# A change to a kernel

A Trainium2 kernel in Tile. Each change is traced through the code before it is run; then its result is given, and at the end why.

## The inputs

From the reference program:

~~~python
D_MODEL = 1024
BATCH = 1
SEQ = 256
DEPTH = 2
HEAD_DIM = 64
N_MIXERS = 2
DSW_GROUPS = ((128, 1), (512, 4), (2048, 16))
DSW_N_GROUPS = len(DSW_GROUPS)
DSW_HEADS_PER_GROUP = D_MODEL // (2 * HEAD_DIM)
DSW_HEADS = DSW_N_GROUPS * DSW_HEADS_PER_GROUP
DSW_OUT_WIDTH = DSW_HEADS_PER_GROUP * HEAD_DIM
MOBA_HEADS = D_MODEL // HEAD_DIM
MOBA_BLOCK = 256
MOBA_TOPK = 3
MOBA_Q_CHUNK = 32
D_FF = 4 * D_MODEL
REL_BUCKETS = 32
REL_MAX_DISTANCE = 2048
BIAS_HEADS = max(DSW_HEADS, MOBA_HEADS)
N_A_LAYERS = (DEPTH + 1) // 2
N_B_LAYERS = DEPTH // 2
EPS = 1e-6
NEG = -1e30
SCALE = HEAD_DIM ** -0.5
N_META = 16
N_Q_HEADS = 8
N_KV_HEADS = 2
GROUP = N_Q_HEADS // N_KV_HEADS
ATTN_WIDTH = N_Q_HEADS * HEAD_DIM
KV_WIDTH = N_KV_HEADS * HEAD_DIM
WINDOW = 128
BLOCK = 128
CONV_CH = D_MODEL // 2
CONV_WIDTH = 31
N_BUCKETS = 32
MAX_DISTANCE = 128
D_FF_2 = 2816
N_EXPERTS = 8
TOP_K = 2
D_EXPERT = 1408
N_DENSE = (DEPTH + 1) // 2
N_MOE = DEPTH // 2
ALPHA = (2 * DEPTH) ** 0.25
def setup_inputs(seed=0):
    out = dict(first_inputs(seed))
    for name, value in second_inputs(seed + 1).items():
        if name != "x":
            out[name + "_2"] = value
    return out
def setup_inputs(seed=0):
    import zlib
    import numpy as np
    out = dict(_drawn_inputs(seed))
    spreads = {}
    factors = {'norm_mix': 3.956,
     'a_q_gain': 8.0,
     'a_k_gain': 8.0,
     'b_q_gain': 8.0,
     'b_k_gain': 8.0,
     'conv_b_2': 4.421,
     'conv_ln_g_2': 6.049,
     'conv_ln_b_2': 8.0,
     'sinks_2': 8.0,
     'rel_bias_2': 2.677}
    for name, (base, spread) in spreads.items():
        noise = np.random.default_rng([zlib.crc32(name.encode()), seed]).standard_normal(out[name].shape)
        drawn = base * np.exp(spread * noise) if base else spread * noise
        out[name] = __import__('jax').numpy.asarray(drawn.astype(out[name].dtype))
    for name, factor in factors.items():
        out[name] = (out[name] * factor).astype(out[name].dtype)
    return out
~~~

## The kernel

This version passes the check below. Parts that the changes do not touch are left out, as marked.

~~~python
import math
from contextlib import ExitStack
import numpy as np
import concourse.bass as bass
import concourse.tile as tile
from concourse import mybir
from concourse._compat import with_exitstack
from concourse.masks import make_identity
import concourse._compat as _compat
def _warn_once_fixed(msg, *args, **kwargs):
    kwargs.pop("level", None)
    pass
_compat.warn_once_per_call_stack = _warn_once_fixed
_compat.log.warn_once_per_call_stack = _warn_once_fixed
try:
    import concourse.bass as _b
    _b.log.warn_once_per_call_stack = _warn_once_fixed
except Exception:
    pass
F = mybir.dt.float32
FR = mybir.dt.float32r
BF = mybir.dt.bfloat16
I32 = mybir.dt.int32
U32 = mybir.dt.uint32
AF = mybir.ActivationFunctionType
OP = mybir.AluOpType
AX = mybir.AxisListType
D = 1024
S = 256
M = 16
L = M + S
HD = 64
NEG = -1e30
ALPHA = 4 ** 0.25
KF = 0.703952253
KT = 4
CW = 512
PT = 2
RAWB = 5
RAWB2 = 3
HB = 5
SUMLAG = 5
RLAG = 3
SLACK = -2.0
CLAG = 4
VL = 383
RATE = 2
NLAG = 4
AHEAD = -1.0
# ... lines 50 to 55 stand in the diff
ER = (1, 1)
LS2 = 1
def _bucket(d, most):
    n = np.maximum(d, 0)
    nf = np.maximum(n, 1).astype(np.float32)
    large = 16 + (np.log(nf / np.float32(16)) / np.float32(math.log(most / 16))
                  * np.float32(16)).astype(np.int32)
    return np.where(n < 16, n, np.minimum(large, 31))
def distance_tables():
    d = 255 - np.arange(VL)
    def hot(dist, most, ok):
        t = np.zeros((33, len(dist)), np.float32)
        i = np.arange(len(dist))
        t[_bucket(dist, most)[ok], i[ok]] = 1.0
        t[32, ~ok] = 1.0
        return t
    dm = 271 - np.arange(271)
    dd = 15 - np.arange(31)
    return np.concatenate([
        hot(d, 2048, (d >= 0) & (d <= 128)),
        hot(d, 2048, (d >= 0) & (d % 4 == 0)),
        hot(d, 2048, (d >= 0) & (d % 16 == 0)),
        hot(d, 2048, d >= 0),
        hot(d, 128, (d >= 0) & (d < 128)),
        hot(dm, 128, dm >= 0),
        hot(dd, 128, dd >= 0),
    ], axis=1)
class Metered:
    def __init__(self, engine, cost):
        self.engine, self.cost, self.time = engine, cost, 0.0
    def __getattr__(self, name):
        f = getattr(self.engine, name)
        def call(*a, **k):
            self.time += self.cost(name, a, k)
            return f(*a, **k)
        return call
def _elements(t):
    return int(np.prod(t.shape[1:]))
def _product_cost(name, a, k):
    moving = k["rhs"] if "rhs" in k else a[1]
    return _elements(moving) * (4 if moving.dtype == F else 1) / 2400
def _vector_cost(name, a, k):
    ts = [t for t in list(a) + list(k.values()) if hasattr(t, "shape")]
    return max(0.2, (0.13 if name == "scalar_tensor_tensor" else 0.08) + max(map(_elements, ts)) / 960)
class Weights:
    def __init__(self, nc, vector, tensor, pool, parts):
        self.nc, self.vector, self.tensor, self.parts = nc, vector, tensor, parts
        self.dma, self.due = 0.0, {}
        self.rings = [(pool, RAWB, [])]
        self.plan, self.raw, self.hl = [], {}, {}
        self.loaded = self.split = self.piece = self.used = self.live = 0
    def add(self, w, rows, c0, cols, width=CW, whole=False):
        for c in range(c0, c0 + cols, width):
            cw = min(width, c0 + cols - c)
            kg = KT * CW // width
            for k in range(0, rows // 128, kg):
                self.plan.append((w, k, min(kg, rows // 128 - k), c, cw, whole))
    def free(self, i):
        return self.used > i if self.plan[i][5] else self.split > i
    def load(self):
        while self.loaded < len(self.plan):
            ring = [r for r in self.rings if len(r[2]) < r[1] or self.free(r[2][-r[1]])]
            if not ring:
                return
            pool, bufs, held = ring[-1]
            w, k, kt, c, cw, _ = self.plan[self.loaded]
            t = pool.tile([128, KT * CW], F, name="raw", bufs=bufs)
            t = t[:, :kt * cw].rearrange("p (k c) -> p k c", c=cw)
            v = w.rearrange("(k p) c -> p k c", p=128)[:, k:k + kt, c:c + cw]
            self.nc.sync.dma_start(t, v)
            self.dma = max(self.dma, self.tensor.time) + kt * cw / 700
            self.due[self.loaded] = self.dma + 2
            self.raw[self.loaded] = t
            held.append(self.loaded)
            self.loaded += 1
    def step(self):
        self.load()
        i = self.split
        if i >= self.loaded or (self.live >= HB and not self.plan[i][5]):
            return False
# ... lines 136 to 150 left out
        self.vector.tensor_tensor(lo, r, hi.bitcast(F), op=OP.subtract)
# ... lines 152 to 179 left out
def two_stacks_kernel(ctx: ExitStack, tc: tile.TileContext, tables,
# ... lines 181 to 192 left out
    psum = ctx.enter_context(tc.tile_pool(name="psum", bufs=1, space=bass.MemoryType.PSUM))
# ... lines 194 to 247 left out
    def since(*key, lag=1):
        return key in marks and clock[0] - marks[key] >= lag
# ... lines 250 to 287 left out
    def later(f, n=1):
        pend.append((clock[0] + n, f))
# ... lines 290 to 292 left out
    def every(g, n=1):
        later(lambda: next(g, "end") == "end" or every(g, n), n)
# ... lines 295 to 305 left out
    def wstat_rows(w, rows, X, ready, evac):
        nk = rows // 128
        acc = [psum.tile([128, 512], F, name="acc", bufs=4) for _ in range(4)]
# ... lines 309 to 323 left out
    def wstat(w, rows, c0, cols, X, n, evac, nt=1, fine=0):
        nk = rows // 128
        for c in range(c0, c0 + cols, CW):
            acc = {}
            for k in range(0, nk, KT):
                kt, cw, ws = weights[0].get(w, k, c)
                sub = 1 if (c - c0) // CW < fine else kt
                for j0 in range(0, kt, sub):
                    for m in range(cw // 128):
                        if k + j0 == 0:
                            acc[m] = psum.tile([128, 512], F, name="acc", bufs=4)
# ... lines 335 to 344 left out
    def xstat(w, rows, c, X, toks, evac, nt=1):
        acc = {}
        nk = rows // 128
        for k in range(0, nk, KT):
            kt, cw, ws = weights[0].get(w, k, c)
            for tt in range(toks):
                if k == 0:
                    acc[tt] = psum.tile([128, 512], F, name="acc", bufs=4)
                o = acc[tt][:, :cw]
                ts = slice(tt * 128, tt * 128 + 128)
                for j in range(kt):
                    xh, xl = X(k + j)
                    hi, lo = ws[j]
                    T.matmul(o, lhsT=xh[:, ts], rhs=hi, start=(k + j == 0), stop=False)
                    T.matmul(o, lhsT=xh[:, ts], rhs=lo, start=False, stop=False)
                    T.matmul(o, lhsT=xl[:, ts], rhs=hi, start=False, stop=(k + j == nk - 1))
                    if toks == 1 and j == 1 and kt > 2:
                        tick(nt)
                if k + kt == nk:
                    evac(tt, o)
                if tt == toks - 1:
                    weights[0].done()
                tick(nt)
    ident = consts.tile([128, 128], F, name="ident")
    make_identity(nc, ident)
    h = state.tile([128, 8, L], F, name="h")
    pool = ctx.enter_context(ExitStack())
    p1 = pool.enter_context(tc.tile_pool(name="p1", bufs=1))
    xin = p1.tile([128, 2, 1536], F, name="v")[:, :, :D]
    for t in range(2):
        nc.sync.dma_start(xin[:, t], x[0, t * 128:t * 128 + 128])
    pa, pg = (p1.tile([128, 512], F, name="zn", bufs=3)[:n, :128] for n in (32, 4))
    A.dma_start(pa[0:16], norm_mix.rearrange("l (k p) -> (l k) p", p=128))
    A.dma_start(pa[16:32], norm_ffn.rearrange("l (k p) -> (l k) p", p=128))
    W.load()
    for i, gn in enumerate((a_q_gain, a_k_gain, b_q_gain, b_k_gain)):
        A.dma_start(pg[i:i + 1].rearrange("o (s d) -> o s d", s=2),
                    bass.AP(tensor=gn.tensor, offset=gn.offset, ap=[[64, 1], [0, 2], [1, 64]]))
    rel1 = consts.tile([33, 24], F, name="rel1")
    G.dma_start(rel1[0:32], rel_bias)
    rel2 = consts.tile([33, 8], F, name="rel2")
    G.dma_start(rel2[0:32], rel_bias_2)
    iot = consts.tile([128, 128], F, name="iot")
    G.iota(iot, pattern=[[1, 128]], base=0, channel_multiplier=0, allow_small_or_imprecise_dtypes=True)
    before = consts.tile([128, 128], BF, name="before")
    G.memset(before, 1.0)
    G.affine_select(before, before, pattern=[[1, 128]], compare_op=OP.is_gt, fill=0.0, base=0, channel_multiplier=-1)
    ones = consts.tile([128, 128], BF, name="ones")
    G.memset(ones, 1.0)
    identr = consts.tile([128, 128], FR, name="identr")
    onesd = consts.tile([128, 128], F, name="onesd")
    onesc = consts.tile([128, 128], F, name="onesc")
    par = consts.tile([128, 36], F, name="par")
    def turn_rows(src, o, n):
        p = psum.tile([128, 512], F, name="st", bufs=3)
        T.transpose(p[:, :n], src, ident[:n, :n])
        V.tensor_copy(par[:, o:o + n], p[:, :n])
    def first_consts():
        V.memset(rel1[32:33], NEG)
        V.memset(rel2[32:33], NEG)
        V.memset(onesd, 1.0 / D)
        V.memset(onesc, 1.0 / 512)
        V.tensor_copy(identr, ident)
        turn_rows(pg, 32, 4)
    scr = {}
    Lg0 = p1.tile([128, 8, 3, 384], F, name="Lg")
    hots = [(rel1, 0, 8, 0, VL), (rel1, 8, 8, VL, VL), (rel1, 16, 8, 2 * VL, VL), (rel1, 0, 16, 3 * VL, VL),
            (rel2, 0, 8, 4 * VL, VL), (rel2, 0, 8, 5 * VL, 271), (rel2, 0, 8, 5 * VL + 271, 31)]
    nc.sync.dma_start(Lg0[:33, 0:5, 2, :VL], tables[:, :5 * VL].rearrange("p (i n) -> p i n", n=VL))
    for i in (5, 6):
        nc.sync.dma_start(Lg0[:33, i, 2, :hots[i][4]], tables[:, hots[i][3]:hots[i][3] + hots[i][4]])
    mt = p1.tile([128, 4, S], F, name="Ohi").rearrange("p k t -> p (k t)")[:M]
    scratch = p1.tile([128, 4, S], F, name="Olo").rearrange("p k t -> p (k t)")
    pb = scratch[:104, 0:128]
    dwr = scratch[:124, 128:384].rearrange("p (l c) -> p l c", l=2)
    rt = scratch[:, 384:448].rearrange("p (k e) -> p k e", k=8)
    parb = consts.tile([128, 104 + 248], F, name="parb")
    sinkb = consts.tile([128, 16], F, name="sinkb")
    rg = consts.tile([128, 8, 9], F, name="rg")
    rsum = consts.tile([128, 2, 8], F, name="rsum")
    for i, (a, n) in enumerate(((emb_ln_g, 8), (emb_ln_b, 8), (ln1_g, 16), (ln1_b, 16), (ln2_g, 16), (ln2_b, 16))):
        r0 = (0, 8, 16, 32, 48, 64)[i]
        v = a.rearrange("(k p) -> k p", p=128) if i < 2 else a.rearrange("l (k p) -> (l k) p", p=128)
        nc.sync.dma_start(pb[r0:r0 + n], v)
    for i, a in enumerate((conv_b, conv_ln_g, conv_ln_b)):
        nc.sync.dma_start(pb[80 + 8 * i:88 + 8 * i], a.rearrange("l (k p) -> (l k) p", p=128))
    for l in range(2):
        nc.sync.dma_start(dwr[:, l], conv_dw[l].rearrange("j (k p) -> (j k) p", p=128))
    nc.sync.dma_start(sinkb, bass.AP(tensor=sinks.tensor, offset=sinks.offset, ap=[[0, 128], [1, 16]]))
# ... lines 434 to 444 stand in the diff
            if i < 3:
                mark("bias", i)
                G.dma_start(Lg0[:, :, i, 0:128], skew(i, 0, 8, 128, 128))
                G.dma_start(Lg0[:, :, i, 128:384], skew(i, 0, 8, 0, 256))
            yield
    def skew(i, h0, nh, off, n, rows=128):
        a = scr[i][:]
        w = a.ap[0][0]
        return bass.AP(tensor=a.tensor, offset=a.offset + h0 * w + off, ap=[[1, rows], [w, nh], [1, n]])
    Lm = consts.tile([128, 17], F, name="Lm")
    def meta_bias():
        a = scr[6][:]
        w = a.ap[0][0]
        for g in range(2):
            for pr in range(2):
                r0, h0 = 64 * g + 32 * pr, 4 * g + pr
                G.dma_start(Lm[r0:r0 + 32, 1:17], bass.AP(
                    tensor=a.tensor, offset=a.offset + h0 * w, ap=[[2 * w, 2], [1, 16], [1, 16]]))
                G.dma_start(Lm[r0:r0 + 32, 0:1], bass.AP(
                    tensor=sinks.tensor, offset=sinks.offset + h0, ap=[[2, 2], [0, 16], [1, 1]]))
    def late_params():
        meta_bias()
        p = psum.tile([128, 512], F, name="st", bufs=3)
        T.transpose(p[:, :104], pb, ident[:104, :104])
        for l in range(2):
            T.transpose(p[:, 104 + 124 * l:228 + 124 * l], dwr[:, l], ident[:124, :124])
        V.tensor_copy(parb, p[:, :352])
        yield
        V.memset(rg[:, :, 8:9], 1.0 / D)
        V.tensor_tensor(rg[:, :, 0:8], rt, parb[:, 24:32, None].to_broadcast([128, 8, 8]), op=OP.mult)
        V.tensor_tensor(rt, rt, parb[:, 40:48, None].to_broadcast([128, 8, 8]), op=OP.mult)
        V.tensor_reduce(rsum[:, 0], rg[:, :, 0:8].rearrange("p k e -> p e k"), AX.X, OP.add)
        V.tensor_reduce(rsum[:, 1], rt.rearrange("p k e -> p e k"), AX.X, OP.add)
        yield
        p = psum.tile([128, 512], F, name="st", bufs=3)
        T.matmul(p[:, :16], lhsT=onesd, rhs=rsum, start=True, stop=True)
        V.tensor_scalar(rsum, p[:, :16].rearrange("p (t e) -> p t e", t=2), float(D), None, op0=OP.mult)
        yield
        p = psum.tile([128, 512], F, name="st", bufs=3)
        for k in range(8):
            T.transpose(p[:, k * M:k * M + M], mt[:, k * 128:k * 128 + 128], ident[:M, :M])
        V.tensor_copy(h[:, :, 0:M], p[:, :8 * M].rearrange("p (k t) -> p k t", k=8))
        mark("setup")
        yield
    def temp(n):
        return work.tile([128, L], F, name="tmp", bufs=6)[:, :n]
    def split_into(hi, lo, src):
        A.activation(hi, src, AF.Copy)
        V.tensor_tensor(lo, src, hi.bitcast(F), op=OP.subtract)
    def rsqrt_steps(xt, y, a):
        V.tensor_scalar(y.bitcast(I32), xt.bitcast(I32), -0.5, float(0x5f1ffff9), op0=OP.mult, op1=OP.add)
        s, c = -1.0, 2.38924456
        for i in range(3):
            V.tensor_tensor(a, y, y, op=OP.mult)
            yield
            V.scalar_tensor_tensor(a, a, s, xt, op0=OP.mult, op1=OP.mult)
            yield
            V.scalar_tensor_tensor(y, a, c, y, op0=OP.add, op1=OP.mult)
            yield
            s, c = -0.5 * KF * KF, 1.5
    def rsqrt(xt, y, a):
        for _ in rsqrt_steps(xt, y, a):
            pass
    def falling(a):
        d = [list(i) for i in a.ap]
        st, n = d[-1]
        return bass.AP(tensor=a.tensor, offset=a.offset + st * (n - 1), ap=d[:-1] + [[-st, n]])
    flip = [0]
    def copy_out(o, i):
        flip[0] ^= 1
        if flip[0]:
            A.activation(o, i, AF.Copy)
        else:
            V.tensor_copy(o, i)
    def new_x():
        return (state.tile([128, 8, L + 2], FR, name="xhi"), state.tile([128, 8, L + 2], FR, name="xlo"))
    def sel_x(xt, a, b):
        return lambda k: (xt[0][:, k, a:b], xt[1][:, k, a:b])
    class Rms:
        def __init__(self, g0):
            self.g0 = g0
            self.x = new_x()
            self.sum = state.tile([128, L], F, name="sum2")[:, :S]
        def add(self, k):
            self.take(k)
            self.square(k)
        def take(self, k):
            g = par[:, self.g0 + k:self.g0 + k + 1]
            hk = h[:, k, M:]
            hi, lo = self.x[0][:, k, M:L], self.x[1][:, k, M:L]
            A.activation(hi, hk, AF.Copy, scale=g)
            V.scalar_tensor_tensor(lo, hk, g, hi.bitcast(F), op0=OP.mult, op1=OP.subtract)
        def square(self, k):
            hk = h[:, k, M:]
            if k == 0:
                A.activation(self.sum, hk, AF.Square)
            else:
                sq = temp(S)
                A.activation(sq, hk, AF.Square)
                V.tensor_tensor(self.sum, self.sum, sq, op=OP.add)
        def end(self):
            p = psum.tile([128, 512], F, name="st", bufs=3)
            T.matmul(p[:, :S], lhsT=onesd, rhs=self.sum, start=True, stop=True)
            self.ms = state.tile([128, L], F, name="sum1")[:, :S]
            V.tensor_scalar(self.ms, p[:, :S], 1e-6, None, op0=OP.add)
        def token_major(self):
            p = psum.tile([128, 512], F, name="st", bufs=3)
            for t in range(2):
                T.transpose(p[:, t * 128:t * 128 + 128], self.ms[:, t * 128:t * 128 + 128], ident)
            xt = work.tile([128, 2], F, name="msxt", bufs=1)
            V.tensor_copy(xt, p.rearrange("p (t c) -> p t c", c=128)[:, 0:2, 0])
            self.e = work.tile([128, 2], F, name="mse", bufs=1)
            V.tensor_scalar(self.e, xt, 1e-6, None, op0=OP.mult)
            y = work.tile([128, 2], F, name="msy", bufs=1)
            rsqrt(xt, y, work.tile([128, 2], F, name="msa", bufs=1))
            self.r = work.tile([128, 2], F, name="msr", bufs=1)
            V.tensor_scalar(self.r, y, KF, None, op0=OP.mult)
        def squared(self):
            y, a = (state.tile([128, L], F, name=nm)[:, :S] for nm in ("rstd", "sum2"))
            yield from rsqrt_steps(self.ms, y, a)
            self.r2 = state.tile([128, L], F, name="mean")[:, :S]
            V.scalar_tensor_tensor(self.r2, y, KF * KF, y, op0=OP.mult, op1=OP.mult)
    def centre(beta, c0):
# ... lines 568 to 575 left out
        p = psum.tile([128, 512], F, name="st", bufs=3)
# ... lines 577 to 585 left out
    class Norm:
# ... lines 587 to 595 left out
        def evac(self, m, acc):
            assert since("centred", lag=0)
# ... lines 598 to 602 left out
        def add(self, k):
# ... lines 604 to 606 left out
            A.activation(hi, hk, AF.Copy, scale=g)
            V.scalar_tensor_tensor(lo, hk, g, hi.bitcast(F), op0=OP.mult, op1=OP.subtract)
            later(lambda: self.sums(k), SUMLAG)
        def sums(self, k):
            hk = self.hk(k)
            if k == 0:
                self.s1, self.s2 = (state.tile([128, L], F, name=nm)[:, :self.n] for nm in ("sum1", "sum2"))
                A.activation(self.s2, hk, AF.Square)
            else:
                sq = temp(self.n)
                A.activation(sq, hk, AF.Square)
                V.tensor_tensor(self.s1, h[:, 0, self.c0:] if k == 1 else self.s1, hk, op=OP.add)
                V.tensor_tensor(self.s2, self.s2, sq, op=OP.add)
        def end(self):
            n = self.n
            p = psum.tile([128, 512], F, name="st", bufs=3)
            T.matmul(p[:, :n], lhsT=onesd, rhs=self.s1, start=True, stop=True)
            q = psum.tile([128, 512], F, name="st", bufs=3)
            T.matmul(q[:, :n], lhsT=onesd, rhs=self.s2, start=True, stop=True)
            self.mean = state.tile([128, L], F, name="mean")[:, :n]
            self.y = state.tile([128, L], F, name="rstd")[:, :n]
            msq = temp(n)
            A.activation(msq, p[:, :n], AF.Square)
            A.activation(self.mean, p[:, :n], AF.Copy)
            v = temp(n)
            V.scalar_tensor_tensor(v, q[:, :n], 1e-5, msq, op0=OP.add, op1=OP.subtract)
            rsqrt(v, self.y, temp(n))
            mark("norm")
        def fix(self, raw, n, o=None, p=128):
            t = temp(n)[:p]
            V.scalar_tensor_tensor(t, self.mean[:p], raw[:, n:n + 1], raw[:, :n], op0=OP.mult, op1=OP.subtract)
            o = t if o is None else o
            V.scalar_tensor_tensor(o, t, -KF, self.y[:p], op0=OP.mult, op1=OP.mult)
            return o, raw[:, n + 1:n + 2]
        def normalise(self, x2):
            g, b = [self.col(self.g0, k) for k in range(8)], [self.col(self.b0, k) for k in range(8)]
            for s in range(10):
                if s < 8:
                    hk = self.hk(s)
                    V.tensor_tensor(hk, hk, self.mean, op=OP.subtract)
                    V.scalar_tensor_tensor(hk, hk, KF, self.y, op0=OP.mult, op1=OP.mult)
                k = s - 1
                if 0 <= k < 8:
                    hk = self.hk(k)
                    if x2:
                        A.activation(x2[0][:, k, self.c0:], hk, AF.Identity, scale=g[k], bias=b[k])
                    A.activation(hk, hk, AF.Identity, scale=g[k], bias=b[k])
                k = s - 2
                if k >= 0 and x2:
                    V.tensor_tensor(x2[1][:, k, self.c0:], self.hk(k), x2[0][:, k, self.c0:].bitcast(F),
                                    op=OP.subtract)
                yield
    class LastNorm(Norm):
        def __init__(self, c0, g0, b0):
            self.c0, self.n, self.g0, self.b0 = c0, L - c0, g0, b0
            self.sums = psum.tile([128, 512], F, name="o", bufs=1)
            self.turned = {}
        def add(self, k):
            if k == 7:
                steps[0] = 0
            sq = temp(S)
            A.activation(sq, self.hk(k), AF.Square)
            later(lambda: self.turn(k, sq), 1 + k // 4)
        def turn(self, k, sq):
            j = k // 4
            halves = [slice(128 * t, 128 * t + 128) for t in range(2)]
            for t, ts in enumerate(halves):
                c = 16 * t
                T.matmul(self.sums[:, c:c + 9], lhsT=self.hk(k)[:, ts], rhs=rg[:, k], start=(k + t == 0),
                         stop=(k == 7), skip_group_check=True)
                T.matmul(self.sums[:, c + 9:c + 10], lhsT=sq[:, ts], rhs=onesd[:, 0:1], start=False, stop=(k == 7),
                         skip_group_check=True)
            for t, ts in enumerate(halves):
                if (j, t) not in self.turned:
                    nm, bufs = ("acc", 4) if j else ("st", 3)
                    self.turned[j, t] = psum.tile([128, 512], F, name=nm, bufs=bufs)
                T.transpose(self.turned[j, t][:, k % 4 * 128:k % 4 * 128 + 128], self.hk(k)[:, ts], ident)
    def first_layer(l, rms, pool):
        marks.clear()
        nG, nH = (3, 8) if l == 0 else (1, 16)
        nv = 512 * nG if l == 0 else 1024
        o_kt = 4 if l == 0 else 8
        Lg = pool.tile([128, nH, nG, 384], F, name="Lg") if l else Lg0
        v = pool.tile([128, 2, nv], F, name="v")
        if l == 0:
            def setup():
                yield from bias_tables()
                yield from late_params()
            later(lambda: every(setup()), 5)
        else:
            mark("setup")
            mark("bias", 3)
            A.dma_start(Lg[:, :, 0, 0:128], skew(3, 0, 16, 128, 128))
            A.dma_start(Lg[:, :, 0, 128:384], skew(3, 0, 16, 0, 256))
        later(rms.end, RLAG + 1)
        later(rms.token_major, RLAG + 2)
        Xf = sel_x(rms.x, M, L)
        mx = pool.tile([128, nH, 2, nG], F, name="mx")
        nmx = pool.tile([128, nH, 2], F, name="nmx")
        den = pool.tile([128, nH, 2], F, name="den")
        rden = pool.tile([128, nH, 2], F, name="rden")
        gs = pool.tile([128, 2], F, name="gs")
        def gains():
            for i, sc in ((0, 0.125), (1, 1.0)):
                V.tensor_scalar(gs[:, i:i + 1], par[:, 32 + 2 * l + i:33 + 2 * l + i], sc * KF, None, op0=OP.mult)
        later(gains, 2)
        halves = ((0, slice(0, 128)), (1, slice(128, 384)))
        ob = {}
        def qk(g, i, dst):
            ss = work.tile([128, 2, 8], F, name="ss", bufs=2)
            y = work.tile([128, 2, 8], F, name="qy", bufs=2)
            accs = []
            def evac(tt, acc):
                accs.append(acc)
                sq = pool.tile([128, 512], F, name="zn", bufs=3)
                A.activation(sq, acc, AF.Square)
                later(lambda: V.tensor_reduce(ss[:, tt], sq.rearrange("p (h d) -> p h d", d=64), AX.X, OP.add))
                if tt == 1:
                    later(norm, 2)
            def norm():
                V.scalar_tensor_tensor(ss, ss, 1.0 / 64, rms.e[:, :, None].to_broadcast([128, 2, 8]),
                                       op0=OP.mult, op1=OP.add)
                rsqrt(ss, y, work.tile([128, 2, 8], F, name="qa", bufs=1))
                for t in range(2):
                    zn = pool.tile([128, 512], F, name="zn", bufs=3)
                    V.tensor_tensor(zn.rearrange("p (h d) -> p h d", d=64),
                                    accs[t].rearrange("p (h d) -> p h d", d=64),
                                    y[:, t, :, None].to_broadcast([128, 8, 64]), op=OP.mult)
                    later(lambda t=t, zn=zn: turn(t, zn), 2 + t)
            def turn(tt, zn):
                p = psum.tile([128, 512], F, name="st", bufs=3)
                for b in range(4):
                    T.transpose(p[:, b * 128:b * 128 + 128], zn[:, b * 128:b * 128 + 128], ident)
                o = dst[:, :, tt * 128:tt * 128 + 128]
                A.activation(o if i else falling(o), p.rearrange("p (i t) -> p i t", i=4), AF.Copy,
                             scale=gs[:, i:i + 1])
                mark("qk", g, i, tt)
            return evac
        def vv(c):
            def evac(tt, acc):
                A.activation(v[:, tt, c:c + 512], acc, AF.Copy, scale=rms.r[:, tt:tt + 1])
                mark("v", c, tt)
            return evac
        qks, sp, O = {}, {}, []
        def scored(u):
            return since("bias", u[0] if l == 0 else 3) and all(since("qk", u[0], i, t) for i in range(2) for t in range(2))
        def score(u):
            g, i = u
            q, k = qks[g]
            hp = slice(64 * (i % 2), 64 * (i % 2) + 64)
            j = i % 8 // 2
            sp[u] = p = psum.tile([128, 512], F, name="st", bufs=3)
            T.matmul(p[:, 0:128], lhsT=q[hp, j, 0:128], rhs=k[hp, j, 0:128], start=True, stop=True)
            T.matmul(p[:, 128:384], lhsT=q[hp, j, 128:256], rhs=k[hp, j, 0:256], start=True, stop=True)
        def biased(u):
            g, i = u
            g = g if l == 0 else 0
            p = sp.pop(u)
            for t, c in halves:
                V.tensor_tensor_reduce(Lg[:, i, g, c], p[:, c], Lg[:, i, g, c], 1.0, -3.0e38, OP.add, OP.max,
                                       mx[:, i, t, g:g + 1])
            if g == nG - 1:
                V.tensor_reduce(nmx[:, i], mx[:, i], AX.X, OP.max, negate=True)
            mark("s", i, g)
        def exps(i):
            for t, c in halves:
                A.activation(Lg[:, i, :, c], Lg[:, i, :, c], AF.Exp, bias=nmx[:, i, t:t + 1],
                             accum_out=den[:, i, t:t + 1])
        def shares(i):
            V.reciprocal(rden[:, i], den[:, i])
            for t, c in halves:
                V.tensor_scalar(Lg[:, i, :, c], Lg[:, i, :, c], rden[:, i, t:t + 1], None, op0=OP.mult)
            mark("p", i)
        def turns(u):
            i, g = u
            sp["t", u] = p = psum.tile([128, 512], F, name="st", bufs=3)
            for b in range(3):
                T.transpose(p[:, b * 128:b * 128 + 128], Lg[:, i, g, b * 128:b * 128 + 128], ident)
        def turned(u):
            i, g = u
            copy_out(Lg[:, i, g], sp.pop(("t", u))[:, :384])
            mark("t", i, g)
        def pv_ready(i):
            return (all(since("t", i, g, lag=LT[l]) for g in range(nG)) and
                    all(since("v", c, t) for c in range(0, nv, 512) for t in range(2)))
        def pv(i):
            if i % 2 == 0:
                ob[0] = psum.tile([128, 512], F, name="o", bufs=1)
            o = ob[0][64 * (i % 2):64 * (i % 2) + 64]
            for g in range(nG):
                c = g * 512 + i * 64
                T.matmul(o[:, 0:256], lhsT=v[:, 0, c:c + 64], rhs=Lg[:, i, g, 0:256], start=(g == 0), stop=False,
                         skip_group_check=True)
                T.matmul(o[:, 128:256], lhsT=v[:, 1, c:c + 64], rhs=Lg[:, i, g, 256:384], start=False,
                         stop=(g == nG - 1), skip_group_check=True)
        def pv_out(i):
            if not O:
                O.extend(pool.tile([128, o_kt, S], FR, name=nm) for nm in ("Ohi", "Olo"))
            if i % 2:
                split_into(*(falling(t[:, i // 2].rearrange("p (t c) -> p t c", c=128)) for t in O),
                           ob[0][:, :S].rearrange("p (t c) -> p t c", c=128))
                mark("o", i // 2)
        free = lambda: 3 if since("setup") else 2
        units = [(g, i) for g in range(3) for i in range(8)] if l == 0 else [(i // 8, i) for i in range(16)]
        lanes.append(lane(range(nH), pv_ready, pv, pv_out))
        lanes.append(lane([(i, g) for i in range(nH) for g in range(nG)], lambda u: since("p", u[0], lag=LP[l]), turns, turned,
                          lambda: free() - len([1 for u in sp if u[0] != "t"])))
        lanes.append(lane(range(nH), lambda i: all(since("s", i, g, lag=LS[l]) for g in range(nG)), exps, shares, lambda: ER[l]))
        lanes.append(lane(units, scored, score, biased, lambda: min(RATE, free() - len(sp))))
        cols = A_COLS if l == 0 else B_COLS
        for g in range(3 if l == 0 else 2):
            if g == 2:
                wait(lambda: since("s", 7, 0, lag=0))
            qks[g] = [pool.tile([128, 4, S], F, name="qk", bufs=4) for _ in range(2)]
            for i in range(2):
                xstat(a_qkv if l == 0 else b_qkv, D, cols[2 * g + i], Xf, 2, qk(g, i, qks[g][i]))
        for c in range(0, nv, 512):
            xstat(a_qkv if l == 0 else b_qkv, D, cols[(6 if l == 0 else 4) + c // 512], Xf, 2, vv(c))
        nrm = Rms(16 + 8 * l)
        def add_h(m, acc):
            V.tensor_tensor(h[:, m, M:], h[:, m, M:], acc, op=OP.add)
            if m:
                nrm.take(m - 1)
        wstat_rows(wo[l], 128 * o_kt, lambda k: (O[0][:, k], O[1][:, k]), lambda k: since("o", k, lag=0), add_h)
        nrm.take(7)
        drain()
        return nrm
    def first_ffn(l, nrm, nxt, pool):
        ahi = pool.tile([128, 32, S], FR, name="ahi")
        alo = pool.tile([128, 32, S], FR, name="alo")
        def norm():
            for k in range(8):
                nrm.square(k)
                yield
            yield
            nrm.end()
            yield
            yield from nrm.squared()
            if l:
                yield from centre(1.0, 0)
        every(norm(), 2)
        us = {}
        def relu2(m, acc):
            us[m] = u = temp(S)
            A.activation(u, acc, AF.Relu)
            V.tensor_tensor(u, u, u, op=OP.mult)
            for k in [m - 1] + [m] * (m % 4 == 3):
                if k in us:
                    split_into(ahi[:, k], alo[:, k], us.pop(k))
        wstat(w1[l], D, 0, 4096, sel_x(nrm.x, M, L), S, relu2, fine=1)
        nx = nxt()
        def add_f(m, acc):
            u = temp(S)
            V.tensor_tensor(u, acc, nrm.r2, op=OP.mult)
            nx.real(m, u)
        wstat(w2[l], 4096, 0, D, lambda k: (ahi[:, k], alo[:, k]), S, add_f)
        return nx
    def rms_real(self, m, u):
        V.tensor_tensor(h[:, m, M:], h[:, m, M:], u, op=OP.add)
        for k in [m - 1] * (m % 4 > 0) + [m] * (m % 4 == 3):
            self.take(k)
            later(lambda k=k: self.square(k), RLAG)
    Rms.real = rms_real
    class EmbNorm(Norm):
        def real(self, m, u):
            assert since("centred", lag=0)
            V.tensor_tensor(h[:, m, M:], h[:, m, M:], u, op=OP.add)
            self.made(m)
    rms = Rms(0)
    for k in range(8):
        p = psum.tile([128, 512], F, name="st", bufs=3)
        for t in range(2):
            T.transpose(p[:, t * 128:t * 128 + 128], xin[:, t, k * 128:k * 128 + 128], ident)
        V.tensor_copy(h[:, k, M:], p[:, :S])
        if k == 1:
            turn_rows(pa, 0, 32)
        if k >= 2:
            rms.take(k - 2)
        if k in (5, 7):
            W.step()
    for k in (6, 7):
        rms.take(k)
    later(first_consts)
    later(lambda: [rms.square(k) for k in range(4)])
    later(lambda: [rms.square(k) for k in range(4, 8)], 2)
    nrm = first_layer(0, rms, p1)
    pool.close()
    with ExitStack() as ph:
        pool = ph.enter_context(tc.tile_pool(name="p2", bufs=1))
        rms = first_ffn(0, nrm, lambda: Rms(8), pool)
    with ExitStack() as ph:
        pool = ph.enter_context(tc.tile_pool(name="p3", bufs=1))
        nrm = first_layer(1, rms, pool)
    with ExitStack() as ph:
        pool = ph.enter_context(tc.tile_pool(name="p4", bufs=1))
        norm = first_ffn(1, nrm, lambda: EmbNorm(0, 0, 8), pool)
    def rows_of(t, a, b):
        for i, v in enumerate((a, b)):
            A.dma_start(t[:, i * D:i * D + D], bass.AP(tensor=v.tensor, offset=v.offset + D, ap=[[0, 128], [1, D]]))
        return t[:, :D], t[:, D:2 * D]
    def second_layer(l, norm, pool):
# ... lines 908 to 929 left out
        def prepare():
            while not since("norm", lag=NLAG):
# ... lines 932 to 934 left out
            for m in range(4):
                while not since("raw", 4 + m):
# ... lines 937 to 949 left out
        later(norm.end, SUMLAG + 1)
# ... lines 951 to 954 left out
        wait(lambda: since("h"))
# ... lines 956 to 958 left out
        def conv():
            for m0 in (0, 2):
                for j in range(31):
                    for m in (m0, m0 + 1):
                        while not since("gx", m):
# ... lines 964 to 972 left out
        def conv_norm():
            yield from conv()
            while not since("s", 7):
                yield
            p = psum.tile([128, 512], F, name="st", bufs=3)
# ... lines 978 to 984 left out
            p = psum.tile([128, 512], F, name="st", bufs=3)
# ... lines 986 to 994 left out
            while not since("sig"):
# ... lines 996 to 1022 left out
        def v_turn():
            p = psum.tile([128, 512], F, name="st", bufs=3)
# ... lines 1025 to 1036 left out
        def score(i):
            hp = slice(64 * (i % 2), 64 * (i % 2) + 64)
            g, m = i // 4, i // 2
            sp[i] = p = psum.tile([128, 512], F, name="st", bufs=3)
# ... lines 1041 to 1058 left out
        def turns(i):
            P = Lg[:, i]
            sp["a", i] = pa_ = psum.tile([128, 512], F, name="st", bufs=3)
# ... lines 1062 to 1064 left out
            sp["b", i] = pb_ = psum.tile([128, 512], F, name="st", bufs=3)
# ... lines 1066 to 1072 left out
        def pv(i):
            if i % 2 == 0:
                ob[0] = psum.tile([128, 512], F, name="o", bufs=1)
# ... lines 1076 to 1080 left out
            mmv = lambda cols, a, b, st, sp: T.matmul(o[rows, cols], lhsT=a, rhs=b, start=st, stop=sp,
# ... lines 1082 to 1091 left out
        def meta():
            p = psum.tile([128, 512], F, name="st", bufs=3)
# ... lines 1094 to 1108 left out
            p = psum.tile([128, 512], F, name="st", bufs=3)
# ... lines 1110 to 1114 left out
            p = psum.tile([128, 512], F, name="st", bufs=3)
# ... lines 1116 to 1127 left out
        lanes.append(lane(range(8), lambda i: since("t", i) and not bg, pv, pv_out))
        lanes.append(lane(range(8), lambda i: since("p", i) and not bg, turns, turned))
        lanes.append(lane(range(8), lambda i: since("s", i, lag=LS2), exps, shares))
# ... lines 1131 to 1149 left out
        wait(lambda: since("gx", 3, lag=0))
# ... lines 1151 to 1154 left out
        every(centre(ALPHA, c0))
# ... lines 1156 to 1158 left out
        wait(lambda: since("cu", lag=0))
# ... lines 1160 to 1176 left out
    def second_ffn(norm, pool):
# ... lines 1178 to 1182 left out
        def prepare():
            while not since("norm", lag=NLAG):
# ... lines 1185 to 1187 left out
            for m in range(4):
                while not since("raw", 1, m):
# ... lines 1190 to 1198 left out
        later(norm.end, SUMLAG + 1)
# ... lines 1200 to 1207 left out
        wait(lambda: since("h"))
# ... lines 1209 to 1244 left out
    def experts(pool, base, oht, ya, oh0=None):
# ... lines 1246 to 1250 left out
        def gather(e):
# ... lines 1252 to 1254 left out
            for k in range(8):
                q = psum.tile([128, 512], F, name="acc", bufs=4)
# ... lines 1257 to 1264 left out
            for i in range(2):
                q = psum.tile([128, 512], F, name="acc", bufs=4)
# ... lines 1267 to 1275 left out
        def expert(e):
# ... lines 1277 to 1284 left out
            def ue(c):
                def f(_, acc):
# ... lines 1287 to 1289 left out
                    def turn():
                        q = psum.tile([128, 512], F, name="acc", bufs=4)
# ... lines 1292 to 1296 left out
                    later(turn, 3)
# ... lines 1298 to 1301 left out
            def de(c):
                def f(_, acc):
# ... lines 1304 to 1308 left out
                    def scatter():
                        for t in range(2):
                            if (t, c) not in ya:
                                nm = "o" if (t, c) == (1, 512) else "st"
                                ya[t, c] = psum.tile([128, 512], F, name=nm, bufs=1 if nm == "o" else 3)
# ... lines 1314 to 1317 left out
                        if (e, c) == (7, 0):
                            later(lambda: whole(0))
                    later(scatter, 3)
# ... lines 1321 to 1337 left out
        for e in range(8):
            if e % 2 and e < 7:
                every(gather(e + 1), 3)
            if e == 6:
# ... lines 1342 to 1344 left out
                every(whole_tokens(), 6)
# ... lines 1346 to 1367 left out
    with ExitStack() as ph:
# ... lines 1369 to 1373 left out
        st = temp(20).rearrange("p (t c) -> p t c", t=2)
        V.tensor_copy(st, sums[:, :, 0:10])
        mean = st[:, :, 8]
        tv, ty, tr, tn = (pool.tile([128, 2], F, name=f"tok{i}") for i in range(4))
        V.tensor_tensor(tv, mean, mean, op=OP.mult)
        V.scalar_tensor_tensor(tv, st[:, :, 9], 1e-5, tv, op0=OP.add, op1=OP.subtract)
# ... lines 1380 to 1400 left out
        for t in range(2):
            V.scalar_tensor_tensor(mc[:, t], rsum[:, 0], mean[:, t:t + 1], st[:, t, 0:8], op0=OP.mult, op1=OP.subtract)
# ... lines 1403 to 1422 left out
        q = psum.tile([128, 512], F, name="st", bufs=3)
# ... lines 1424 to 1479 left out
~~~

## The check

Each version is built for the chip and then run in the instruction-level simulator with its race detector on. The run must end, and the outputs must be finite and agree with the reference within bounds. A version can fail by a data race, a semaphore race, a deadlock, NaN or inf, wrong values, a read of memory that it has not written, or a refusal by the build. The simulator fills memory that was never written with NaN and refuses most reads of bytes that still belong to an earlier tile. Tile gives a tile its slot at its first write; tiles of one tag take their slots in the order in which the code first writes them, while other ready work may be reordered; a deadlock over slots is found when the kernel is built.

## Change 1, to the kernel above

~~~diff
--- before.py
+++ after.py
@@ -50,6 +50,8 @@
 MIX = (-1, 2)
 BEHIND = 2.0
 CT = 3
+BORD = (0, 1, 2, 3, 4, 5, 6)
+PTB = 3
 LS = (0, 1)
 LP = (1, 1)
 LT = (1, 1)
@@ -434,11 +436,11 @@
     nc.sync.dma_start(rt, router[0].rearrange("(k p) e -> p k e", p=128))
     nc.sync.dma_start(mt, meta_tokens)
     def bias_tables():
-        for i in (0, 1, 3, 4, 5, 6, 2):
+        for i in BORD:
             r, h0, nh, o, n = hots[i]
             p = psum.tile([128, 512], F, name="st", bufs=3)
             T.matmul(p[:nh, :n], lhsT=r[:, h0:h0 + nh], rhs=Lg0[:33, i, 2, :n], start=True, stop=True)
-            t = p1.tile([128, 384], F, name="pT", bufs=3)
+            t = p1.tile([128, 384], F, name="pT", bufs=PTB)
             A.activation(t[:nh, :n], p[:nh, :n], AF.Copy)
             scr[i] = dram.tile([nh, n], F, name=f"scr{i}")
             G.dma_start(scr[i], t[:nh, :n])
~~~

### Trace

1. The diff, hunk by hunk.
- Hunk 1 adds the constants `BORD = (0, 1, 2, 3, 4, 5, 6)` and `PTB = 3`.
- Hunk 2a changes the loop of `bias_tables` from the order (0, 1, 3, 4, 5, 6, 2) to `BORD`. It touches `Lg0[:33, i, 2, :n]`, PSUM tag "st", tag "pT", `scr[i]`, the skew DMAs into `Lg0[:, :, i, ...]` and the marks `("bias", i)`.
- Hunk 2b replaces `bufs=3` of "pT" by `PTB`.

2. Hunk 2b. `PTB` is 3, so "pT" has three slots of 384 fp32 as before and SBUF use does not change.

3. Staging. `Lg0` is `[128, 8, 3, 384]`, indexed (partition, head, group, column). The lines `nc.sync.dma_start(Lg0[:33, 0:5, 2, :VL], tables...)` and `Lg0[:33, i, 2, :hots[i][4]]` for i = 5, 6 place one-hot table i in head slot i of group 2. All seven tables sit in the group 2 plane until their matmul `rhs=Lg0[:33, i, 2, :n]` has read them.

4. The writes in the loop. For `i < 3`, the lines `G.dma_start(Lg0[:, :, i, 0:128], skew(i, 0, 8, 128, 128))` and `Lg0[:, :, i, 128:384]` fill all 128 partitions, all 8 heads and columns 0 to 383 of group i. For i = 0 and 1 that misses the staging plane. For i = 2 it covers every staged table. The old order placed 2 last, after all seven matmuls had been traced.

5. The new order by hand.
- Trip i=0: reads head 0, group 2 (table 0, n=383), produces `scr[0]` of [8, 383], writes group 0.
- Trip i=1: reads head 1, group 2, writes group 1.
- Trip i=2: reads head 2, group 2, still intact, produces a right `scr[2]`, then overwrites `Lg0[:, 0:8, 2, 0:384]`.
- Trip i=3: reads `Lg0[:33, 3, 2, :383]`, nh=16.
- Trips i=4, 5, 6: read heads 4, 5, 6 with n = 383, 271, 31.

Do trips 3 to 6 still see their one-hot tables? No line restages them, so they read the skewed group 2 bias.

6. Is it a race or an unwritten read? All accesses are on the one tile `Lg0` under Tile, which tracks read-after-write in trace order. The matmul of trip 3 is traced after the skew DMAs of trip 2 and waits for them, and those DMAs wait for the matmuls of trips 0 to 2. The bytes are written and belong to `Lg0`. The skew reads stay in bounds: offset 128+127+127 = 382 and 0+127+255 = 382, both under 383. Neither B nor G arises.

7. The values read. Row p of the group 2 skew, column c below 128, is `scr[2][h, 128+p+c]`, with d = 255 − index = 127−p−c. The entry is a bias only where d ≥ 0 and d % 16 == 0. Otherwise row 32 of the one-hot table selects `rel1[32]`, set by `V.memset(rel1[32:33], NEG)`, giving −1e30. Columns 128 and up use index p+(c−128), with the same rule. About 15 of 16 entries are −1e30.

8. The product in trip 3. The output is the sum over 33 partitions of `rel1[k, h]` × rhs[k, c]. The term k=32 is (−1e30) × rhs[32, c]. At c=0, p=32: d = 95, 95 % 16 = 15, so rhs is −1e30. The product is 1e60, beyond the fp32 maximum of about 3.4e38, and becomes +inf. The Trainium skill, "TensorE: Matmul & The Clock Gate", gives accumulation as FP32 into PSUM. The other 32 terms are at most near 1e30 and cannot cancel it. Trips 4 to 6 use `rel2`, whose row 32 is also `NEG`, and overflow in the same way.

9. Propagation. `A.activation(t[:nh, :n], p[:nh, :n], AF.Copy)` carries inf into "pT" and `scr[3]`. Layer 1 loads it by `skew(3, 0, 16, ...)`. `biased` adds scores and takes the max, so `mx` is +inf and `nmx` is −inf. `exps` then forms inf + (−inf) = NaN, which passes through `shares`, `pv` and `add_h` into `h`. The uses of `scr[4]` and `scr[5]` are in lines left out.

10. Remaining places. `mark("bias", 2)` comes four steps earlier, after a right `scr[2]`. Group 2 scoring also needs `since("qk", 2, ...)`, which follows `wait(lambda: since("s", 7, 0, lag=0))`. Should `biased` reach group 2 before trip 6, masked entries stay near −1e30. "st" and "pT" are each written and read within one trip, seven allocations as before, so no slot cycle forms. `meta_bias` needs `scr[6]`, which exists after the last trip.

11. Weighing. Operands, shapes and space are unchanged, so the build should succeed. The overwrite is ordered, so the first fault is the overflow in the trip 3 matmul, certain on every schedule. The forecast is inf in the bias tables, followed by NaN in layer 1 attention and the output.

Verdict before the run: it produces NaN or inf (chance of passing: 2 in 100).

### Result

The version produced NaN or inf.

~~~text
NonfiniteError: st_531 has 5808 nonfinite elements, 94.7780678851175%
~~~

## Trying a fix

Steps 5 and 8 found this fault. `st_531` is the "st" product of trip 3: it has 16 × 383 = 6128 elements, and 5808 nonfinite ones are the printed 94.778 percent. The group 2 fill has to follow the matmul of the last trip.

~~~diff
--- before.py
+++ after.py
@@ -445,8 +445,9 @@
             scr[i] = dram.tile([nh, n], F, name=f"scr{i}")
             G.dma_start(scr[i], t[:nh, :n])
-            if i < 3:
-                mark("bias", i)
-                G.dma_start(Lg0[:, :, i, 0:128], skew(i, 0, 8, 128, 128))
-                G.dma_start(Lg0[:, :, i, 128:384], skew(i, 0, 8, 0, 256))
+            g = 2 if i == BORD[-1] else i
+            if g < 2 or i == BORD[-1]:
+                mark("bias", g)
+                G.dma_start(Lg0[:, :, g, 0:128], skew(g, 0, 8, 128, 128))
+                G.dma_start(Lg0[:, :, g, 128:384], skew(g, 0, 8, 0, 256))
             yield
     def skew(i, h0, nh, off, n, rows=128):
~~~

The products keep the order of `BORD`, and `scr[2]` is still made in trip 2. Groups 0 and 1 are filled in their own trips, and group 2 in trip 6, after all seven tables are read. `mark("bias", 2)` returns to the seventh trip, as in the passing kernel, so scoring keeps its gate. No tile or slot is added. The small risk left is the shifted order of the `scr` transfers on one queue, which Tile's dependencies cover. Chance of passing: 95 in 100.

The patched version passed the check.

The run confirms that filling group 2 in the trip of `BORD[-1]` removes the overflow and brings in no other failure; the patched version was not run on a chip. The patch cures the fault and keeps the order of the products. It gives up the fill and `mark("bias", 2)` in trip 2. It also relies on `BORD` ending in a table other than 0 or 1, whose own group would otherwise stay unfilled.

## Why change 1 failed

The deciding rule comes from the code: the fill of the group 2 plane must come after every matmul that reads `Lg0[:33, i, 2, :n]`, because that plane holds all seven one-hot tables. Before the change, table 2 came last in the loop, and that alone protected these lines. A chip would be harmed too (not run): the traced order puts the overwrite ahead of the matmuls, so tables 3 to 6 would be built from wrong operands.

The trace in hindsight. Steps 4, 5 and 8 decided it, and they hold. The estimate "About 15 of 16" in step 7 comes out on partition 32 as 363 of 383: six columns below 128 and fourteen from 128 on are unmasked. Step 10 rested in part on left-out lines for `lane`, `wait` and `mark`; the failing run showed no earlier build refusal or deadlock, and the patched version passed. The failing run stopped at `st_531`, so it did not show the overflow in trips 4 to 6 (step 8) or the NaN path of step 9.

To carry over. When a loop is reordered and its inputs are staged inside a tile that the same loop later fills, list for each trip the bytes read and the bytes written, and check that each fill comes after every reader of the staged bytes it overwrites. Outside `tile_critical`, Tile follows the traced order of conflicting accesses to one tile, so such a mistake shows as wrong or infinite values and not as a race.
